# A change to a kernel

A Trainium2 kernel in raw Bass for eight cores. Each change is traced through the code before it is run; then its result is given, and at the end why.

## The inputs

From the reference program:

~~~python
D_MODEL = 1024
BATCH = 8
SEQ = 4096
DEPTH = 1
DEC_BATCH = 16
DEC_SEQ = 16
PAST_LEN = 2048
CHUNK = 64
N_Q_HEADS = 16
N_KV_HEADS = 2
HEAD_DIM = 64
Q_PER_KV = N_Q_HEADS // N_KV_HEADS
ATTN_WIDTH = N_Q_HEADS * HEAD_DIM
KV_WIDTH = N_KV_HEADS * HEAD_DIM
WINDOW = 128
WINDOW_CHUNKS = WINDOW // CHUNK
GMLP_WIDTH = 1024
GMLP_GROUPS = 4
GMLP_GROUP_DIM = GMLP_WIDTH // GMLP_GROUPS
GMLP_CHUNK = 128
NUM_BUCKETS = 32
MAX_DISTANCE = 128
D_FF = 2816
EPS = 1e-6
NEG_INF = -1e30
IN_WIDTH = ATTN_WIDTH + 2 * KV_WIDTH + 2 * GMLP_WIDTH + 2 * D_MODEL
SPLIT_POINTS = (ATTN_WIDTH,
                ATTN_WIDTH + KV_WIDTH,
                ATTN_WIDTH + 2 * KV_WIDTH,
                ATTN_WIDTH + 2 * KV_WIDTH + GMLP_WIDTH,
                ATTN_WIDTH + 2 * KV_WIDTH + 2 * GMLP_WIDTH,
                ATTN_WIDTH + 2 * KV_WIDTH + 2 * GMLP_WIDTH + D_MODEL)
def setup_inputs(seed: int = 0) -> dict:
    key = jax.random.key(seed)
    ks = jax.random.split(key, 24)
    f32 = jnp.float32
    def nrm(k, shape, scale):
        return jax.random.normal(k, shape, f32) * scale
    n_cache = min(WINDOW, PAST_LEN)
    return {
        'x_prompt': nrm(ks[0], (BATCH, SEQ, D_MODEL), 1.0),
        'x_sample': nrm(ks[1], (DEC_BATCH, DEC_SEQ, D_MODEL), 1.0),
        'cache_win_k': nrm(ks[2], (DEPTH, DEC_BATCH, n_cache, N_KV_HEADS, HEAD_DIM), 1.0),
        'cache_win_v': nrm(ks[3], (DEPTH, DEC_BATCH, n_cache, N_KV_HEADS, HEAD_DIM), 1.0),
        'rel_bias_table': nrm(ks[4], (NUM_BUCKETS, N_Q_HEADS), 0.5),
        'norm_gains': 1.0 + nrm(ks[5], (DEPTH, 6, D_MODEL), 0.05),
        'ffn1_w_gate': nrm(ks[6], (DEPTH, D_MODEL, D_FF), D_MODEL ** -0.5),
        'ffn1_w_up': nrm(ks[7], (DEPTH, D_MODEL, D_FF), D_MODEL ** -0.5),
        'ffn1_w_down': nrm(ks[8], (DEPTH, D_FF, D_MODEL), D_FF ** -0.5),
        'w_in': nrm(ks[9], (DEPTH, D_MODEL, IN_WIDTH), D_MODEL ** -0.5),
        'attn_sinks': nrm(ks[10], (DEPTH, N_Q_HEADS), 0.5),
        'gmlp_ln_g': 1.0 + nrm(ks[11], (DEPTH, GMLP_WIDTH), 0.05),
        'gmlp_ln_b': nrm(ks[12], (DEPTH, GMLP_WIDTH), 0.02),
        'gmlp_w_s': nrm(ks[13], (DEPTH, GMLP_GROUPS, GMLP_CHUNK, GMLP_CHUNK), GMLP_CHUNK ** -0.5),
        'gmlp_b_s': 1.0 + nrm(ks[14], (DEPTH, GMLP_GROUPS, GMLP_CHUNK), 0.05),
        'w_branch_attn': nrm(ks[15], (DEPTH, ATTN_WIDTH, D_MODEL), ATTN_WIDTH ** -0.5),
        'w_branch_gmlp': nrm(ks[16], (DEPTH, GMLP_WIDTH, D_MODEL), GMLP_WIDTH ** -0.5),
        'w_out': nrm(ks[17], (DEPTH, D_MODEL, D_MODEL), D_MODEL ** -0.5),
        'ffn2_w_gate': nrm(ks[18], (DEPTH, D_MODEL, D_FF), D_MODEL ** -0.5),
        'ffn2_w_up': nrm(ks[19], (DEPTH, D_MODEL, D_FF), D_MODEL ** -0.5),
        'ffn2_w_down': nrm(ks[20], (DEPTH, D_FF, D_MODEL), D_FF ** -0.5),
    }
~~~

## The kernel

This version passes the check below. Parts that the changes do not touch are left out, as marked.

~~~python
import math
from contextlib import ExitStack
import numpy as np
import concourse.bass as bass
import concourse.mybir as mybir
from concourse.bass_utils import run_bass_kernel_spmd
F32 = mybir.dt.float32
BF16 = mybir.dt.bfloat16
I32 = mybir.dt.int32
AF = mybir.ActivationFunctionType
ALU = mybir.AluOpType
D = 1024
DFF = 2816
INW = 5376
SEQ = 4096
TT = 512
NPT = SEQ // TT
EPS = 1e-6
NEG = -30000.0
NSLOT = 6
NCONV = 8
NPB = 3
MAGIC = float(0x5F3759DF)
SEMS = ("gate up sx silu act siluS actS sqo ym xd sq hb hT nw kcopy vcopy krows kvS gv gvS u uS kk vv kr "
        "q qcopy qcS sga sgb gelu ugelu down dpiece bn vn score neg expo es esx pv norm carry ga tga gb tgb sgS "
        "gvc gat gadd gm gatS gmS bg ba t1 t2 mg mS mgS vnS vp init lp ld dinit tsc bias0 bias1 kvo gvo yo").split()
SEMS += ["ring%d" % s for s in range(NSLOT)] + ["conv%d" % s for s in range(NCONV)]
SEMS += ["tr%d" % s for s in range(5)] + ["pt%d" % s for s in range(4)] + ["at0", "at1", "xl0", "xl1", "xm0", "xm1", "lnS", "xs"]
SEMS += ["xi%d" % s for s in range(4)] + ["xw%d" % s for s in range(4)] + ["wb%d" % s for s in range(NSLOT)] + ["rc%d" % s for s in range(NSLOT)]
class Marks:
    def __init__(self, known):
        self.known = known
        self.count = {}
        self.value = {}
    def up(self, name, *key, by=1):
        self.count[name] = self.count.get(name, 0) + by
        self.value[(name,) + key] = self.count[name]
        return by
    def at(self, name, *key):
        return self.known[(name,) + key] if self.known else 1
class Waits:
    def __init__(self, engine, marks, sems):
        self.engine, self.marks, self.sems = engine, marks, sems
        self.passed = {}
    def wait_ge(self, name, *key):
        v = self.marks.at(name, *key)
        if self.passed.get(name, 0) < v:
            self.engine.wait_ge(self.sems[name], v)
            self.passed[name] = v
def t5_bucket_np(rel):
    half = 16
    max_exact = 8
    ret = np.where(rel > 0, half, 0)
    n = np.abs(rel)
    nf = np.maximum(n, 1).astype(np.float32)
    large = max_exact + (np.log(nf / np.float32(max_exact)) / np.float32(math.log(128 / max_exact))
                         * np.float32(half - max_exact)).astype(np.int32)
    large = np.minimum(large, half - 1)
    return ret + np.where(n < max_exact, n, large)
def piece_list():
    ffn = [[], []]
    for f in (1, 2):
        for j in range(11):
            ffn[f - 1] += [("g%d" % f, j), ("u%d" % f, j)]
        ffn[f - 1] += [("d%d" % f, j) for j in range(11)]
    mix = []
    for nm in ("kv", "q", "gv", "ga", "gb", "u", "ba", "bg", "o"):
        mix += [(nm, j) for j in range(1 if nm == "kv" else 4)]
    return ffn[0] + mix + ffn[1]
PIECES = piece_list()
NPIECE = len(PIECES)
PER = 33
BASE = {"F1": 0, "M": PER, "F2": 2 * PER}
KV, QQ, GV, GA, GB, UU, BA, BG, OO = 0, 1, 5, 9, 13, 17, 21, 25, 29
def down_parts(j):
    if j < 5:
        return [(0, [4 * j + i for i in range(4)])]
    if j == 5:
        return [(0, [20, 21]), (1, [0, 1])]
    return [(1, [2 + 4 * (j - 6) + i for i in range(4)])]
class Stage:
    def __init__(self, ph, t):
        self.ph, self.t = ph, t
        self.first, self.last, self.samp = t == 0, t == NPT - 1, t == 0
        self.units = ["S", 1, 2, 3, 0] if self.samp else [0, 1, 2, 3]
        self.n = 5 if self.samp else 4
TILES = [(0, 1, 2, 3, 4, 5, 6, 7)]
def schedule():
    out = []
    for grp in TILES:
        out += [Stage("F1", t) for t in grp] + [Stage("M", t) for t in grp]
        out += [Stage("F2", t) for t in grp[-2:] + grp[:-2]]
    return out
SCHED = schedule()
def holder(k):
    done = [i for i in range(k) if SCHED[i].t % 2 == SCHED[k].t % 2]
    return done[-1] if done else None
def follower(k):
    after = [i for i in range(k + 1, len(SCHED)) if SCHED[i].t % 2 == SCHED[k].t % 2]
    return after[0] if after and SCHED[after[0]].t != SCHED[k].t else None
def fresh(k):
    return all(s.t != SCHED[k].t for s in SCHED[:k])
BATCHES = [(0, 8), (8, 16), (16, 22)]
def window(samp):
    n = 24 if samp else 16
    out = [("Q", 0), ("Q", 1), ("Q", 2), ("Q", 3), ("S", 0), ("Q", 4), ("Q", 5), ("S", 1), ("Q", 6), ("Q", 7), ("S", 2)]
    fill = []
    for half in range(2):
        fill += [("GV", 4 * half + tt) for tt in range(4)] + ([("GVS", half)] if samp else [])
    fill += [("GA", c) for c in range(8)] + [("GB", c) for c in range(8)]
    per = len(fill) / (n - 3)
    spent = 0
    for i in range(3, n):
        while fill and (spent < per * (i - 2) - 0.3 or i == n - 1):
            spent += 1
            out.append(fill.pop(0))
        out.append(("S", i))
        if samp and i >= 5:
            out.append(("P", i - 5))
        elif i % 2 and i >= 5:
            out += [("P", i - 5), ("P", i - 4)]
    if samp:
        out += [("U", 0), ("P", n - 5), ("U", 1), ("GE", 0), ("P", n - 4), ("U", 2), ("P", n - 3), ("U", 3), ("LN", 0),
                ("P", n - 2), ("U", 4), ("U", 5), ("P", n - 1), ("LN", 1), ("U", 6), ("U", 7), ("LN", 2)]
    else:
        out += [("U", 0), ("U", 1), ("GE", 0), ("U", 2), ("P", n - 4), ("P", n - 3), ("U", 3), ("U", 4), ("LN", 0), ("U", 5),
                ("P", n - 2), ("P", n - 1), ("LN", 1), ("U", 6), ("U", 7), ("LN", 2)]
    out += [("BA", 0), ("BA", 1), ("BA", 2), ("BA", 3), ("GT", 0), ("GT", 1), ("BA", 4), ("GT", 2), ("GT", 3), ("BA", 5),
            ("GT", 4), ("GT", 5), ("BA", 6), ("GT", 6), ("GT", 7), ("BA", 7)]
    return out + ([("GTS", 0)] if samp else [])
PLAN = {1: 5, 2: 5, 3: 5, 4: 5, 5: 5, 6: 4, 7: 4, 8: 4, 9: 4, 10: 4, 11: 4, 12: 5, 13: 4, 14: 4, 15: 4}
CONV_AT = [(k, 4 * n) for k in PLAN for n in range(PLAN[k])]
FILLS = {"Q": (QQ, "q", "qcopy"), "GA": (GA, "ga", "tga"), "GB": (GB, "gb", "tgb"), "U": (UU, "u", "ugelu")}
def build_program(known=None):
    nc = bass.Bass("TRN2", target_bir_lowering=False)
    marks = Marks(known)
    up = marks.up
    def din(name, shape, dt=F32):
        return nc.dram_tensor(name, list(shape), dt, kind="ExternalInput").ap()
    def dout(name, shape, dt=F32):
        return nc.dram_tensor(name, list(shape), dt, kind="ExternalOutput").ap()
    xp = din("xp", [SEQ, D])
    xs = din("xs", [32, D])
    ck = din("ck", [2, 128, 128])
# ... lines 145 to 147 left out
    W = {
# ... lines 149 to 167 left out
    wsc = nc.dram_tensor("wsc", [NPIECE, 128, 2048], BF16, kind="Internal").ap()
    xsc = nc.dram_tensor("xsc", [SEQ, D], F32, kind="Internal").ap()
    tsc = nc.dram_tensor("tsc", [16, 384], F32, kind="Internal").ap()
    with ExitStack() as es:
        def sb(name, shape, dt):
            return es.enter_context(nc.sbuf_tensor(name, list(shape), dt))
        ps = es.enter_context(nc.psum_tensor("ps", [128, 4096], F32))
# ... lines 175 to 186 left out
        biasT = sb("biasT", [128, 16, 256], F32)
        xbuf = sb("xbuf", [128, 2, 4, D], F32)
        xsb = sb("xsb", [32, D], F32)
        hTs = [sb("hT0", [128, 8, TT], BF16), sb("hT1", [128, 8, TT], BF16)]
        hTS = sb("hTS", [128, 8, 32], BF16)
        hbS = sb("hbS", [32, D], BF16)
        ring = sb("ring", [128, NSLOT, 2048], BF16)
        kT = sb("kT", [128, 640], BF16)
        kTS = sb("kTS", [128, 32], BF16)
        Vaug = sb("Vaug", [128, 5, 2, 65], BF16)
        VnewS = sb("VnewS", [16, 2, 2, 65], BF16)
        bufABC = sb("bufABC", [128, 24, TT], BF16)
        act = bufABC[:, 0:22, :]
        qT, AT, uT = bufABC[:, 0:8, :], bufABC[:, 8:16, :], bufABC[:, 16:24, :]
# ... lines 201 to 210 left out
        bufD = sb("bufD", [128, 4, D], BF16)
        bufE = sb("bufE", [128, 8, TT], BF16)
        vn, sgbT = bufD, bufE
        mT = bufD.rearrange("p a b -> p (a b)").rearrange("p (c t) -> p c t", c=8)
# ... lines 215 to 232 left out
        PT = sb("PT", [128, NPB, 8, 128], BF16)
# ... lines 234 to 259 left out
        S = {name: es.enter_context(nc.semaphore("s_" + name)) for name in SEMS}
        block = es.enter_context(nc.Block())
        def bank(k, b):
            b = b ^ (4 * (k % 2))
            return ps[:, b * 512:(b + 1) * 512]
        def bank2(k, b):
            b = b ^ (4 * (k % 2))
            return ps[:, b * 512:(b + 2) * 512]
        def x_of(st, u):
            return xsb[:, :] if u == "S" else xbuf[:, st.t % 2, u, :]
        def rows(u):
            return 32 if u == "S" else 128
        def col(u):
            return 4 if u == "S" else u
        def post_bank(half, u):
            if u == "S":
                return 5 if half else 0
            return u if half else 4 + u
        def post_buf(k, u):
            if u == "S":
                return postS
            if SCHED[k].ph == "M":
                return postM[:, u * 1024:(u + 1) * 1024]
            return (postD if u < 2 else postE)[:, (u % 2) * 1024:(u % 2 + 1) * 1024]
        def gv_of(u):
            return gvS_f if u == "S" else gvbuf[:, u, :]
        def slot_of(k, i):
            n = k * PER + i
            return n, n % NSLOT
        def use_pool(k):
            return k >= 3
        def pre_tag(k):
            return ("ln", k - 1) if k and SCHED[k - 1].ph == "M" else ("pre", k)
        def earlier(k, u):
            done = [i for i in range(k) if SCHED[i].t == SCHED[k].t]
            return done[-1] if done else None
        def swapped(k):
            p = holder(k)
            return p is not None and SCHED[p].t != SCHED[k].t
        def carry_of(k):
            return max(i for i in range(k) if SCHED[i].ph == "M")
        def groups(k):
            return 24 if SCHED[k].samp else 16
        def t1_buf(k, c):
            h = hTs[k % 2].rearrange("p a b -> p (a b)").bitcast(F32)
            return h[:, c * 512:(c + 1) * 512] if c < 4 else gvbuf[:, (c - 4) // 2, (c % 2) * 512:(c % 2 + 1) * 512]
        def sga_buf(k, c):
            return hTs[(k + 1) % 2][:, c, :]
        def npt(k):
            return 3 if SCHED[k].samp else 4
        def pt_buf(k, i):
            s = i % npt(k)
            return PT[:, s] if s < 3 else PTx
        def p_buf(k, i):
            s = i % npt(k)
            return Pb[:, s] if s < 3 else Pbx
        def u_bank(c):
            return (6, 7, 2, 3)[c % 4]
        def ba_banks(k):
            return (2, 3) if SCHED[k].samp else (2, 3, 4, 5)
        def group(k, i):
            qb, g = i // 4, i % 4
            if qb >= 4:
                s = qb - 4
                return dict(Q=16, s=s, qb=qb, g=g, lo=0, n=144)
            return dict(Q=128, s=None, qb=qb, g=g, lo=128 if SCHED[k].first and qb == 0 else 0, n=256)
        def piece_done(k, i):
            st = SCHED[k]
            last = st.units[-1]
            if st.ph != "M":
                if i < 22:
                    fc = i // 2 * 2 + 1
# ... lines 332 to 335 left out
            if i == KV:
                return ("kr", k) if st.samp or st.last else ("vv", k)
            if GV <= i < GA:
                return ("gvS", k, (i - GV) // 2) if st.samp else ("gv", k, 4 * ((i - GV) // 2) + 3)
            if i < OO:
                base, name = [(b, nm) for b, nm in ((QQ, "q"), (GA, "ga"), (GB, "gb"), (UU, "u"), (BA, "ba"), (BG, "bg")) if i >= b][-1]
                c = 2 * (i - base) + 1
                return ("sx", k, name, c) if st.samp else (name, k, c)
            return ("down", k, (i - OO) // 2, last) if (i - OO) % 2 else ("dpiece", k, i - OO)
        def conv_aps(i, dst):
            kind, j = PIECES[i]
            eight = dst.rearrange("p (kc n) -> p kc n", kc=8)
            if kind in ("g1", "u1", "g2", "u2", "ba", "bg"):
                return [(eight, W[kind][:, j * 256:(j + 1) * 256].rearrange("(kc p) n -> p kc n", p=128))]
            if kind in ("d1", "d2"):
                res, at = [], 0
                for half, fcs in down_parts(j):
                    r0, n = fcs[0] * 128, len(fcs)
                    res.append((dst[:, at:at + n * 512].rearrange("p (fc n) -> p fc n", fc=n),
                                W[kind][r0:r0 + n * 128, half * 512:(half + 1) * 512].rearrange("(fc p) n -> p fc n", p=128)))
                    at += n * 512
                return res
            if kind in ("o", "gv"):
                src = W["o"] if kind == "o" else W["win"]
                c0 = (j // 2) * 512 + (0 if kind == "o" else 2304)
                k0 = (j % 2) * 4
                return [(dst.rearrange("p (kc n) -> p kc n", kc=4),
                         src[:, c0:c0 + 512].rearrange("(kc p) n -> p kc n", p=128)[:, k0:k0 + 4, :])]
            win = W["win"]
            if kind == "q":
                res = []
                for lc in range(2):
                    for g in range(2):
                        col0 = (g * 8 + 2 * j + lc) * 64
                        res.append((eight[:, :, lc * 128 + g * 64:lc * 128 + (g + 1) * 64],
                                    win[:, col0:col0 + 64].rearrange("(kc p) n -> p kc n", p=128)))
                return res
            c0 = {"kv": 1024, "u": 1280, "ga": 3328, "gb": 4352}[kind] + j * 256
            return [(eight, win[:, c0:c0 + 256].rearrange("(kc p) n -> p kc n", p=128))]
        @block.tensor
        def tensor_program(e):
            w = Waits(e, marks, S)
            def piece(k, i):
                n, slot = slot_of(k, i)
                w.wait_ge(("ring%d" if k else "rc%d") % slot, n)
                return slot
            def begin(k, b):
                if k == 0:
                    return
                half, u = b // 4, b % 4
                w.wait_ge("ym", k - 1, half, u)
                if SCHED[k - 1].samp and b == 1:
                    w.wait_ge("ym", k - 1, 1, "S")
                if SCHED[k - 1].samp and b == 4:
                    w.wait_ge("ym", k - 1, 0, "S")
            def hT_ready(k):
                for u in SCHED[k].units:
                    w.wait_ge("hT", k, u)
# ... lines 394 to 415 left out
            def bias_init(n):
                w.wait_ge("bias%d" % (n // 4))
                if n < 2:
                    begin(1, 7 - n)
                else:
                    w.wait_ge("ld", "bias", n - 2)
                e.matmul(out=bank(1, 7 - n % 2), lhsT=jsb, rhs=(stmp if n // 4 else ustg)[:, n % 4, :], start=True,
                         stop=True).then_inc(S["lp"], up("lp", "bias", n))
            def fm_group(k, slot, lc, rhs, b, kc0=0):
                for kc in range(8):
                    ins = e.matmul(out=bank(k, b), lhsT=ring[:, slot, kc * 256 + lc * 128:kc * 256 + (lc + 1) * 128],
                                   rhs=rhs[:, kc, :], start=(kc == 0), stop=(kc == 7))
                return ins
            def fm_sample(k, slot, lc, rhs, b, c0):
                for kc in range(8):
                    ins = e.matmul(out=bank(k, b)[:, c0:c0 + 32],
                                   lhsT=ring[:, slot, kc * 256 + lc * 128:kc * 256 + (lc + 1) * 128],
                                   rhs=rhs[:, kc, :], start=(kc == 0), stop=(kc == 7))
                return ins
# ... lines 435 to 511 left out
            def scores(k, i):
# ... lines 513 to 529 left out
                w.wait_ge("qcopy", k, 2 * g + 1)
                if s is not None:
                    w.wait_ge("qcS", k)
                    w.wait_ge("ld", "end")
                for c in (2 * g, 2 * g + 1):
                    for kh in range(2):
                        r = slice(kh * 64, (kh + 1) * 64)
                        o = bank(k, set0 + kh)[0:Q, (c % 2) * 256:(c % 2 + 1) * 256]
                        if s is None:
                            q0 = gr["qb"] * 128
                            ins = e.matmul(out=o[:, lo:256], lhsT=qT[r, c, q0:q0 + 128], rhs=kT[r, q0 + lo:q0 + 256],
# ... lines 541 to 574 left out
            def mixer(k):
# ... lines 576 to 607 left out
                for kind, c in window(st.samp):
# ... lines 609 to 657 left out
                    elif kind in FILLS:
                        base, name, done = FILLS[kind]
                        b = u_bank(c) if kind == "U" else 6 + nfill % 2
                        if nfill < 2:
                            begin(k, b)
                        elif kind != "U" or c < 2:
                            w.wait_ge(*freed[nfill - 2])
                        elif c < 4:
# ... lines 666 to 672 left out
                        if st.samp:
                            if kind == "GA":
                                w.wait_ge("qcS", k)
                            elif kind == "U":
# ... lines 677 to 732 left out
            for k, st in enumerate(SCHED):
                if st.ph == "M":
                    mixer(k)
                else:
                    ffn(k)
        @block.scalar
        def scalar_program(e):
            w = Waits(e, marks, S)
            def x_ready(k, u):
                p = earlier(k, u) if u == "S" else holder(k)
                if p is None:
                    if u == "S":
                        w.wait_ge("xs")
                    elif k == 0:
                        w.wait_ge("xi%d" % u, 0)
                    else:
                        w.wait_ge("xl1", 1)
                elif u == "S" or SCHED[p].t == SCHED[k].t:
                    w.wait_ge("xd", p, u)
                else:
                    if SCHED[p].ph == "F2":
                        w.wait_ge("xl%d" % (SCHED[k].t % 2), k)
                    else:
                        w.wait_ge("xm%d" % (SCHED[k].t % 2), k, 3)
            def prenorm_sq(k, n, buf):
                st = SCHED[k]
                u = st.units[n]
                if k:
                    w.wait_ge("nw", pre_tag(k - 1), 0)
                x_ready(k, u)
                if n:
                    w.wait_ge("sq", k, st.units[n - 1])
                e.activation(out=buf[0:rows(u), :], in_=x_of(st, u), func=AF.Square,
                             scale=1.0 / 32, accum_out=ssq[0:rows(u), col(u):col(u) + 1]).then_inc(S["sq"], up("sq", k, u))
            def prenorm_scale(k):
                st = SCHED[k]
                w.wait_ge("nw", pre_tag(k), 11)
                for u in st.units:
                    e.activation(out=hbS[:, :] if u == "S" else hb[:, u, :], in_=x_of(st, u), func=AF.Copy,
                                 scale=rpre[0:rows(u), col(u):col(u) + 1]).then_inc(S["hb"], up("hb", k, u))
            def post_sq(k):
                st = SCHED[k]
                if k:
                    w.wait_ge("nw", ("post", k - 1), 0)
                last = None
                for half in range(2):
                    for u in st.units:
# ... lines 780 to 782 left out
                        e.activation(out=junk[0:rows(u), 0:512], in_=bank(k, post_bank(half, u))[0:rows(u), :], func=AF.Square,
                                     scale=1.0 / 32 if st.ph == "M" else 2.0 / 32, accum_out=pss[0:rows(u), half, col(u):col(u) + 1]).then_inc(S["sqo"], up("sqo", k, half, u))
                        last = (k, half, u)
            def ffn(k):
# ... lines 787 to 808 left out
            def exps(k, i):
# ... lines 810 to 815 left out
                elif i == 3 and SCHED[k - 1].samp:
                    w.wait_ge("xd", k - 1, "S")
                w.wait_ge("neg", k, i)
                for kh in range(2):
# ... lines 820 to 828 left out
            def mixer(k):
# ... lines 830 to 836 left out
                for kind, c in window(st.samp):
                    if kind == "S" or (kind, c) == ("U", 0):
                        for i in waiting:
                            exps(k, i)
                        waiting = [c] if kind == "S" else []
                        if kind == "S" and c >= groups(k) - SCHED[k + 1].n:
                            for u in SCHED[k - 1].units:
                                w.wait_ge("xd", k - 1, u)
                            prenorm_sq(k + 1, c - groups(k) + SCHED[k + 1].n, bufABC[:, 16:18, :].rearrange("p a b -> p (a b)"))
                    b = 6 + nfill % 2
# ... lines 847 to 861 left out
                    elif kind == "GE":
                        w.wait_ge("gvc", k, 9 if st.samp else 7)
                        for u in (0, 1, 2, 3, "S") if st.samp else (0, 1, 2, 3):
                            e.activation(out=gv_of(u), in_=gv_of(u), func=AF.Gelu).then_inc(S["gelu"], up("gelu", k, u))
                    elif kind in ("GA", "GB"):
                        a = kind.lower()
                        w.wait_ge(a, k, c)
# ... lines 869 to 878 left out
                    elif kind == "U":
                        if c == 0:
                            for u in SCHED[k - 1].units:
                                w.wait_ge("xd", k - 1, u)
                            w.wait_ge("sq", k + 1, SCHED[k + 1].units[-1])
                        w.wait_ge("u", k, c)
                        e.activation(out=uT[:, c, :], in_=bank(k, u_bank(c)), func=AF.Gelu).then_inc(S["ugelu"], up("ugelu", k, c))
                        if st.samp and c == 7:
                            w.wait_ge("sx", k, "u", 7)
                            e.activation(out=uTS.rearrange("p c t -> p (c t)"), in_=bank(k, 5)[:, 0:256], func=AF.Gelu).then_inc(
                                S["ugelu"], up("ugelu", k, "S"))
                    if kind in FILLS or kind in ("GV", "GVS"):
                        nfill += 1
                w.wait_ge("vn", k, 2)
# ... lines 893 to 902 left out
            for k, st in enumerate(SCHED):
                if st.ph == "M":
                    mixer(k)
                else:
                    ffn(k)
        @block.vector
        def vector_program(e):
# ... lines 910 to 929 left out
            def rstd_free(k):
                for u in SCHED[k].units:
                    w.wait_ge("sq", k, u)
                if k:
                    for u in SCHED[k - 1].units:
                        w.wait_ge("hb", k - 1, u)
            def prenorm_rstd(k):
                st = SCHED[k]
                rstd_free(k)
                e.tensor_scalar(out=nwv[:, 0:st.n], in0=ssq[:, 0:st.n], scalar1=EPS, scalar2=None,
                                op0=ALU.add).then_inc(S["nw"], up("nw", ("pre", k), 0))
                newton(("pre", k), rpre[:, 0:st.n], st.n)
            def prenorm_gain(k):
                st = SCHED[k]
                gi = {"F1": 0, "M": 1, "F2": 2}[st.ph]
                for u in st.units:
                    P = rows(u)
                    h = hTS[:, :, :] if u == "S" else hTs[k % 2][:, :, u * 128:(u + 1) * 128]
                    w.wait_ge("tr%d" % col(u), k)
                    w.wait_ge("dinit", "gcol")
                    e.tensor_tensor(out=h, in0=h, in1=gcol[:, gi, :].unsqueeze(2).to_broadcast([128, 8, P]),
                                    op=ALU.mult).then_inc(S["hT"], up("hT", k, u))
            def post_gain(k):
# ... lines 953 to 959 left out
                for half in range(2):
                    cols = slice(half * 512, (half + 1) * 512)
                    for u in st.units:
                        P = rows(u)
# ... lines 964 to 966 left out
            def post_rstd(k):
                n = SCHED[k].n
                e.scalar_tensor_tensor(out=nwv[:, 0:n], in0=pss[:, 0, 0:n], scalar=EPS if SCHED[k].ph == "M" else 4.0 * EPS,
                                       in1=pss[:, 1, 0:n], op0=ALU.add, op1=ALU.add).then_inc(
                    S["nw"], up("nw", ("post", k), 0))
                newton(("post", k), rpost[:, k % 2, 0:n], n)
            def post_add(k, units):
                st, par = SCHED[k], k % 2
                w.wait_ge("nw", ("post", k), 11)
                for u in units:
                    P = rows(u)
                    w.wait_ge("ym", k, 1, u)
                    e.scalar_tensor_tensor(out=x_of(st, u), in0=post_buf(k, u)[0:P, :], scalar=rpost[0:P, par, col(u):col(u) + 1],
                                           in1=x_of(st, u), op0=ALU.mult, op1=ALU.add).then_inc(S["xd"], up("xd", k, u))
            def init(step):
                if step == 0:
# ... lines 983 to 1008 left out
            def bias_init(n):
                w.wait_ge("lp", "bias", n)
                e.tensor_copy(out=biasT[:, 2 * n:2 * n + 2, :].rearrange("p h q -> p (h q)"), in_=bank(1, 7 - n % 2)).then_inc(
                    S["ld"], up("ld", "bias", n))
                if n == 7:
                    w.wait_ge("ld", "bias", 7)
                    e.memset(biasT[0:64, :, 192:256], NEG)
                    e.memset(biasT[64:128, :, 0:64], NEG).then_inc(S["ld"], up("ld", "mask"))
# ... lines 1017 to 1112 left out
            def gv_stats(k, u):
                P = rows(u)
                w.wait_ge("gelu", k, u)
                if u != 0:
                    w.wait_ge("bn", k, 3 if u == "S" else u - 1)
                for hh in range(2):
                    e.bn_stats(out=bnst[0:P, hh, :], in_=gv_of(u)[0:P, hh * 512:(hh + 1) * 512]).then_inc(
                        S["bn"], up("bn", k, u, hh))
                w.wait_ge("bn", k, u, 1)
                e.bn_aggr(out=mv5[0:P, col(u), :], in_=bnst[0:P, :, :].rearrange("p a b -> p (a b)")).then_inc(
                    S["bn"], up("bn", k, u))
            def gv_norm(k):
# ... lines 1125 to 1130 left out
                rstd_free(k + 1)
                e.tensor_scalar(out=nwv[:, :], in0=var[:, :], scalar1=EPS, scalar2=None,
                                op0=ALU.add).then_inc(S["nw"], up("nw", ("ln", k), 0))
                newton(("ln", k), rstd[:, :], 10)
# ... lines 1135 to 1241 left out
            e.memset(VnewS[:, :, :, 64:65], 1.0).then_inc(S["init"], up("init", "P"))
            prenorm_gain(0)
            for k, st in enumerate(SCHED):
                if st.ph == "M":
                    mixer(k)
                else:
                    ffn(k)
        @block.gpsimd
        def gpsimd_program(e):
            w = Waits(e, marks, S)
            def x_load(k):
                t = SCHED[k].t
                src = xp if fresh(k) else xsc
                e.dma_start(out=xbuf[:, t % 2, :, :],
                            in_=src[t * TT:(t + 1) * TT, :].rearrange("(tt p) d -> p tt d", p=128)).then_inc(
                    S["xl%d" % (t % 2)], up("xl%d" % (t % 2), k, by=16))
            def mixer(k):
                st = SCHED[k]
                for kind, c in window(st.samp):
                    if kind in ("GA", "GB"):
                        a = kind.lower()
                        w.wait_ge("t" + a, k, c)
                        e.tensor_scalar(out=sga_buf(k, c) if kind == "GA" else sgbT[:, c, :], in0=sgt[:, c % 2, :], scalar1=0.5,
                                        scalar2=0.5, op0=ALU.mult, op1=ALU.add).then_inc(S["s" + a], up("s" + a, k, c))
                    if (kind, c) == ("LN", 2):
                        w.wait_ge("nw", ("ln", k), 11)
                        if st.samp:
                            w.wait_ge("vnS", k, 2)
                        e.tensor_scalar(out=vn[:, 3, :], in0=gvbuf[:, 3, :], scalar1=mv5[:, 3, 0:1], scalar2=rln[:, 3:4],
                                        op0=ALU.subtract, op1=ALU.mult).then_inc(S["vp"], up("vp", k, 3))
                    elif kind == "GT":
                        w.wait_ge("gadd", k, c)
                        w.wait_ge("ugelu", k, c)
                        e.tensor_tensor(out=gmT[:, c, :], in0=stmp[:, c % 2, :], in1=uT[:, c, :], op=ALU.mult).then_inc(
                            S["gm"], up("gm", k, c))
                for c in range(8):
                    w.wait_ge("t1", k, c)
                    w.wait_ge("t2", k, c)
                    e.tensor_tensor(out=mT[:, c, :], in0=sgt[:, c % 2, :], in1=t1_buf(k, c), op=ALU.add).then_inc(
                        S["mg"], up("mg", k, c))
            def finish(k):
                st = SCHED[k]
                for u in st.units:
                    w.wait_ge("xd", k, u)
                    if u == "S":
                        e.dma_start(out=ys, in_=xsb[:, :]).then_inc(S["yo"], up("yo", k, u, by=16))
                    else:
                        r0 = st.t * TT + u * 128
                        e.dma_start(out=yp[r0:r0 + 128, :], in_=xbuf[:, st.t % 2, u, :]).then_inc(S["yo"], up("yo", k, u, by=16))
                n = follower(k)
                if n is not None:
                    w.wait_ge("yo", k, st.units[-1])
                    if not fresh(n):
                        for u in range(4):
                            w.wait_ge("xw%d" % u, earlier(n, 0))
                    x_load(n)
            for i in range(PER):
                slot = i % NSLOT
                if i >= NSLOT:
                    w.wait_ge(*piece_done(0, i - NSLOT))
                    w.wait_ge("wb%d" % slot, i - NSLOT)
                for d_ap, s_ap in conv_aps(i, ring[:, slot, :]):
                    e.dma_start(out=d_ap, in_=s_ap).then_inc(S["rc%d" % slot], up("rc%d" % slot, i, by=16))
                if i == 6:
                    x_load(1)
            convs = 0
            def convert(i):
                n = convs
                for d_ap, s_ap in conv_aps(i, wsc[i]):
                    c = n % NCONV
                    if n >= NCONV:
                        w.wait_ge("conv%d" % c, n - NCONV)
                    e.dma_start(out=d_ap, in_=s_ap).then_inc(S["conv%d" % c], up("conv%d" % c, n, by=16))
                    n += 1
                return n
            for k, st in enumerate(SCHED):
                if st.ph == "M" and use_pool(k):
                    mixer(k)
                for i in range(PER, NPIECE):
                    if CONV_AT[i - PER][0] == k:
                        if st.ph != "M":
                            w.wait_ge("gate", k, CONV_AT[i - PER][1])
                        convs = convert(i)
                if st.ph == "F2":
                    finish(k)
            w.wait_ge("yo", len(SCHED) - 1, 3)
# ... lines 1328 to 1330 left out
        def sync_program(e):
            w = Waits(e, marks, S)
            def init_load(out_ap, in_ap, slow=False, mark=None):
                if slow:
                    ins = e.dma_start(out=out_ap, in_=in_ap, allow_slow_non_contiguous=True)
                else:
                    ins = e.dma_start(out=out_ap, in_=in_ap)
                ins.then_inc(S["dinit"], up("dinit", *([mark] if mark else []), by=16))
            for tt in range(4):
                e.dma_start(out=xbuf[:, 0, tt, :], in_=xp[tt * 128:(tt + 1) * 128, :]).then_inc(
                    S["xi%d" % tt], up("xi%d" % tt, 0, by=16))
            e.dma_start(out=xsb[:, :], in_=xs).then_inc(S["xs"], up("xs", by=16))
            for i3 in range(3):
                init_load(gcol[:, i3, :], gains[2 * i3, :].rearrange("(kc p) -> p kc", p=128), slow=True, mark="gcol")
            def first_loads():
# ... lines 1346 to 1356 left out
                init_load(lbcol[:], lnb[0, :].rearrange("(kc p) -> p kc", p=128), slow=True)
                init_load(bsb.rearrange("p g i -> p (g i)"), bsd.to_broadcast([128, 512]))
                init_load(sink[:], sinks.to_broadcast([128, 16]))
                for s in range(2):
                    for g in range(4):
                        init_load(wsTs_f[16 * s:16 * s + 16, g, 16 * s:16 * s + 16], wsd[g, 0:16, 0:16].rearrange("i j -> j i"), slow=True)
                up("dinit", by=0)
            def table_out():
                w.wait_ge("ld", "tst")
                e.dma_start(out=tsc, in_=tst[:]).then_inc(S["tsc"], up("tsc", by=16))
            def bias_loads():
                w.wait_ge("tsc")
                for u in SCHED[0].units:
                    w.wait_ge("xd", 0, u)
                for h in range(2):
                    src = bass.AP(tensor=tsc.tensor, offset=h * 8 * 384, ap=[[1, 128], [384, 8], [1, 256]])
                    dst = (stmp[:, :, :] if h else ustg).rearrange("p c n -> p (c n)").rearrange("p (h q) -> p h q", h=8)
                    e.dma_start(out=dst, in_=src).then_inc(S["bias%d" % h], up("bias%d" % h, by=16))
            def swap_out(k, u):
                n = follower(k)
                if n is None or SCHED[k].ph == "F2":
                    return
                t = SCHED[k].t
                w.wait_ge("xd", k, u)
                r0 = t * TT + u * 128
                e.dma_start(out=xsc[r0:r0 + 128, :], in_=xbuf[:, t % 2, u, :]).then_inc(S["xw%d" % u], up("xw%d" % u, k, by=16))
            def swap_in(k, u):
                n = follower(k)
                if n is None or SCHED[k].ph == "F2":
                    return
                tn = SCHED[n].t
                w.wait_ge("xw%d" % u, k)
                r0 = tn * TT + u * 128
                e.dma_start(out=xbuf[:, tn % 2, u, :], in_=(xp if fresh(n) else xsc)[r0:r0 + 128, :]).then_inc(
                    S["xm%d" % (tn % 2)], up("xm%d" % (tn % 2), n, u, by=16))
            first_conv = [0] * (PER + 1)
            for i in range(PER, NPIECE):
                first_conv.append(first_conv[-1] + len(conv_aps(i, wsc[i])))
            def write_back(i):
                slot = i % NSLOT
                w.wait_ge("rc%d" % slot, i)
                e.dma_start(out=wsc[i], in_=ring[:, slot, :]).then_inc(S["wb%d" % slot], up("wb%d" % slot, i, by=16))
            def ring_load(k, i):
                if k >= len(SCHED):
                    return
                n, slot = slot_of(k, i)
                p = BASE[SCHED[k].ph] + i
                if p < PER:
                    w.wait_ge("wb%d" % (p % NSLOT), p)
                for c in range(first_conv[p], first_conv[p + 1]):
                    w.wait_ge("conv%d" % (c % NCONV), c)
                if n >= NSLOT:
                    w.wait_ge(*piece_done(*divmod(n - NSLOT, PER)))
                e.dma_start(out=ring[:, slot, :], in_=wsc[p]).then_inc(S["ring%d" % slot], up("ring%d" % slot, n, by=16))
            def hT_transposes(k):
                if k >= len(SCHED):
                    return
                st = SCHED[k]
                for u in st.units:
                    w.wait_ge("hb", k, u)
                    p = earlier(k, "S") if u == "S" else k - 2
                    if p is not None and p >= 0:
                        if SCHED[p].ph == "M" and u == "S":
                            w.wait_ge("sx", p, "u", 7)
                        elif SCHED[p].ph == "M":
                            w.wait_ge("mg", p, 7)
                        else:
                            w.wait_ge("sx" if SCHED[p].samp else "up", *((p, "u", 21) if SCHED[p].samp else (p, 21)))
                    if SCHED[k - 1].ph == "M" and u != "S" and k:
                        w.wait_ge("t1", k - 1, 7)
                    out = hTS[:, :, :] if u == "S" else hTs[k % 2][:, :, u * 128:(u + 1) * 128]
                    e.dma_start_transpose(out=out, in_=hbS[:, :] if u == "S" else hb[:, u, :]).then_inc(
                        S["tr%d" % col(u)], up("tr%d" % col(u), k, by=16))
            def P_transpose(k, i):
                Q = group(k, i)["Q"]
                s = i % npt(k)
                if i >= npt(k):
                    w.wait_ge("pv", k, i - npt(k))
                w.wait_ge("expo", k, i)
                e.dma_start_transpose(out=pt_buf(k, i)[:, :, 0:Q], in_=p_buf(k, i)[0:Q].rearrange("p a b -> p (a b)")).then_inc(
                    S["pt%d" % s], up("pt%d" % s, k, i, by=16))
            def A_transpose(k, qb):
                w.wait_ge("norm", k, 4 * qb + 3)
                if qb == 0:
                    for u in SCHED[k - 1].units:
                        w.wait_ge("xd", k - 1, u)
                out = ATS[:, :, (qb - 4) * 16:(qb - 3) * 16] if qb >= 4 else AT[:, :, qb * 128:(qb + 1) * 128]
                e.dma_start_transpose(out=out, in_=obuf[0:16 if qb >= 4 else 128, qb % 2, :, :].rearrange("p h d -> p (h d)")).then_inc(
                    S["at%d" % (qb % 2)], up("at%d" % (qb % 2), k, qb, by=16))
            def mixer(k):
                st = SCHED[k]
                n = groups(k)
                i = 0
                while i <= KV + NSLOT:
                    ring_load(k, i)
                    i += 1
                if st.samp:
                    for u in (0, 1):
                        w.wait_ge("xd", k - 1, u)
                    e.dma_start(out=lngS, in_=lng.to_broadcast([32, D])).then_inc(S["lnS"], up("lnS", 0, by=16))
                    e.dma_start(out=lnbS, in_=lnb.to_broadcast([32, D])).then_inc(S["lnS"], up("lnS", by=16))
                base = {"Q": QQ, "GA": GA, "GB": GB, "U": UU, "BA": BA}
                for kind, c in window(st.samp):
                    if kind == "S" and c < 4:
                        swap_out(k - 1, c)
                    elif kind == "S" and c < 8:
                        swap_in(k - 1, c - 4)
                    if (kind, c) == ("S", 1):
                        if st.samp:
                            w.wait_ge("krows", k)
                            e.dma_start(out=nks, in_=kvst[0:32, 0:128]).then_inc(S["kvo"], up("kvo", "nk", by=16))
                            e.dma_start(out=nvs, in_=kvst[0:32, 128:256]).then_inc(S["kvo"], up("kvo", "S", by=16))
                        elif st.last:
                            w.wait_ge("krows", k)
                            e.dma_start(out=wkp, in_=kvst[:, 0:128]).then_inc(S["kvo"], up("kvo", "wk", by=16))
                            e.dma_start(out=wvp, in_=kvst[:, 128:256]).then_inc(S["kvo"], up("kvo", "wv", by=16))
                    if kind == "S" and c:
                        P_transpose(k, c - 1)
                    elif (kind, c) == ("U", 0):
                        P_transpose(k, n - 1)
                    elif st.samp and (kind, c) == ("GT", 4):
                        w.wait_ge("vnS", k, 2)
                        e.dma_start(out=gvs, in_=gvS_o).then_inc(S["gvo"], up("gvo", by=16))
                    elif kind == "P" and c % 4 == 3:
                        A_transpose(k, c // 4)
                    p = -1
                    if kind in base and c % 2:
                        p = base[kind] + c // 2
                    elif (kind, c % 4) == ("GV", 3):
                        p = GV + c // 2
                    while i <= p + NSLOT and i < PER:
                        ring_load(k, i)
                        i += 1
                while i < PER:
                    ring_load(k, i)
                    i += 1
                hT_transposes(k + 1)
            hT_transposes(0)
            for k, st in enumerate(SCHED):
                if st.ph == "M":
                    mixer(k)
                    continue
                for i in range(PER):
                    if k == 0 and i == 2:
                        first_loads()
                    if k == 0 and i == 22:
                        table_out()
                    if k and i in (10, 11, 12, 13):
                        swap_out(k - 1, i - 10)
                    if k and i in (15, 17, 19, 21):
                        swap_in(k - 1, (i - 15) // 2)
                    if k == 1 and i == 12:
                        bias_loads()
                    if k == 0:
                        write_back(i)
                    else:
                        ring_load(k, i)
                    if i == (20 if k == 0 else 26):
                        hT_transposes(k + 1)
    return nc, marks
_CACHE = {}
def kernel(x_prompt, x_sample, cache_win_k, cache_win_v, rel_bias_table, norm_gains,
           ffn1_w_gate, ffn1_w_up, ffn1_w_down, w_in, attn_sinks, gmlp_ln_g, gmlp_ln_b,
           gmlp_w_s, gmlp_b_s, w_branch_attn, w_branch_gmlp, w_out,
           ffn2_w_gate, ffn2_w_up, ffn2_w_down):
    f = lambda a: np.ascontiguousarray(np.asarray(a, dtype=np.float32))
    if "nc" not in _CACHE:
        _CACHE["nc"] = build_program(build_program()[1].value)[0]
    nc = _CACHE["nc"]
# ... lines 1526 to 1538 left out
    }
    xp = f(x_prompt)
    xs = f(x_sample)
    ckk = f(cache_win_k[0]).reshape(16, 128, 128)
    cvv = f(cache_win_v[0]).reshape(16, 128, 128)
    in_maps = []
    for c in range(8):
        m = dict(shared)
        m["xp"] = xp[c]
        m["xs"] = np.ascontiguousarray(xs[2 * c:2 * c + 2].reshape(32, D))
        m["ck"] = np.ascontiguousarray(ckk[2 * c:2 * c + 2])
# ... lines 1550 to 1552 left out
    R = res.results
    y_prompt = np.stack([np.asarray(r["yp"]) for r in R], 0).astype(np.float32)
    y_sample = np.concatenate([np.asarray(r["ys"]).reshape(2, 16, D) for r in R], 0).astype(np.float32)
    win_k = np.stack([np.asarray(r["wkp"]).reshape(128, 2, 64) for r in R], 0)[None].astype(np.float32)
    win_v = np.stack([np.asarray(r["wvp"]).reshape(128, 2, 64) for r in R], 0)[None].astype(np.float32)
    new_k = np.concatenate([np.asarray(r["nks"]).reshape(2, 16, 2, 64) for r in R], 0)[None].astype(np.float32)
    new_v = np.concatenate([np.asarray(r["nvs"]).reshape(2, 16, 2, 64) for r in R], 0)[None].astype(np.float32)
    gv = np.concatenate([np.asarray(r["gvs"]).reshape(2, 16, D) for r in R], 0)[None].astype(np.float32)
    return (y_prompt, y_sample, win_k, win_v, new_k, new_v, gv)
~~~

## The check

Each version is built for the chip and then run in the instruction-level simulator with its race detector on. The run must end, and the outputs must be finite and agree with the reference within bounds. A version can fail by a data race, a semaphore race, a deadlock, NaN or inf, wrong values, a read of memory that it has not written, or a refusal by the build. The simulator fills memory that was never written with NaN and refuses most reads of bytes that still belong to an earlier tile.

## Change 1, to the kernel above

~~~diff
--- before.py
+++ after.py
@@ -372,6 +372,23 @@
                 return res
             c0 = {"kv": 1024, "u": 1280, "ga": 3328, "gb": 4352}[kind] + j * 256
             return [(eight, win[:, c0:c0 + 256].rearrange("(kc p) n -> p kc n", p=128))]
+        def swap_out(e, w, k, u):
+            n = follower(k)
+            if n is None or SCHED[k].ph == "F2":
+                return
+            t = SCHED[k].t
+            w.wait_ge("xd", k, u)
+            r0 = t * TT + u * 128
+            e.dma_start(out=xsc[r0:r0 + 128, :], in_=xbuf[:, t % 2, u, :]).then_inc(S["xw%d" % u], up("xw%d" % u, k, by=16))
+        def swap_in(e, w, k, u):
+            n = follower(k)
+            if n is None or SCHED[k].ph == "F2":
+                return
+            tn = SCHED[n].t
+            w.wait_ge("xw%d" % u, k)
+            r0 = tn * TT + u * 128
+            e.dma_start(out=xbuf[:, tn % 2, u, :], in_=(xp if fresh(n) else xsc)[r0:r0 + 128, :]).then_inc(
+                S["xm%d" % (tn % 2)], up("xm%d" % (tn % 2), n, u, by=16))
         @block.tensor
         def tensor_program(e):
             w = Waits(e, marks, S)
@@ -1257,9 +1274,13 @@
                     S["xl%d" % (t % 2)], up("xl%d" % (t % 2), k, by=16))
             def mixer(k):
                 st = SCHED[k]
+                for u in range(4):
+                    swap_out(e, w, k - 1, u)
                 for kind, c in window(st.samp):
                     if kind in ("GA", "GB"):
                         a = kind.lower()
+                        if kind == "GA" and c < 4:
+                            swap_in(e, w, k - 1, c)
                         w.wait_ge("t" + a, k, c)
                         e.tensor_scalar(out=sga_buf(k, c) if kind == "GA" else sgbT[:, c, :], in0=sgt[:, c % 2, :], scalar1=0.5,
                                         scalar2=0.5, op0=ALU.mult, op1=ALU.add).then_inc(S["s" + a], up("s" + a, k, c))
@@ -1372,23 +1393,6 @@
                     src = bass.AP(tensor=tsc.tensor, offset=h * 8 * 384, ap=[[1, 128], [384, 8], [1, 256]])
                     dst = (stmp[:, :, :] if h else ustg).rearrange("p c n -> p (c n)").rearrange("p (h q) -> p h q", h=8)
                     e.dma_start(out=dst, in_=src).then_inc(S["bias%d" % h], up("bias%d" % h, by=16))
-            def swap_out(k, u):
-                n = follower(k)
-                if n is None or SCHED[k].ph == "F2":
-                    return
-                t = SCHED[k].t
-                w.wait_ge("xd", k, u)
-                r0 = t * TT + u * 128
-                e.dma_start(out=xsc[r0:r0 + 128, :], in_=xbuf[:, t % 2, u, :]).then_inc(S["xw%d" % u], up("xw%d" % u, k, by=16))
-            def swap_in(k, u):
-                n = follower(k)
-                if n is None or SCHED[k].ph == "F2":
-                    return
-                tn = SCHED[n].t
-                w.wait_ge("xw%d" % u, k)
-                r0 = tn * TT + u * 128
-                e.dma_start(out=xbuf[:, tn % 2, u, :], in_=(xp if fresh(n) else xsc)[r0:r0 + 128, :]).then_inc(
-                    S["xm%d" % (tn % 2)], up("xm%d" % (tn % 2), n, u, by=16))
             first_conv = [0] * (PER + 1)
             for i in range(PER, NPIECE):
                 first_conv.append(first_conv[-1] + len(conv_aps(i, wsc[i])))
@@ -1457,10 +1461,6 @@
                     e.dma_start(out=lnbS, in_=lnb.to_broadcast([32, D])).then_inc(S["lnS"], up("lnS", by=16))
                 base = {"Q": QQ, "GA": GA, "GB": GB, "U": UU, "BA": BA}
                 for kind, c in window(st.samp):
-                    if kind == "S" and c < 4:
-                        swap_out(k - 1, c)
-                    elif kind == "S" and c < 8:
-                        swap_in(k - 1, c - 4)
                     if (kind, c) == ("S", 1):
                         if st.samp:
                             w.wait_ge("krows", k)
@@ -1502,9 +1502,9 @@
                     if k == 0 and i == 22:
                         table_out()
                     if k and i in (10, 11, 12, 13):
-                        swap_out(k - 1, i - 10)
+                        swap_out(e, w, k - 1, i - 10)
                     if k and i in (15, 17, 19, 21):
-                        swap_in(k - 1, (i - 15) // 2)
+                        swap_in(e, w, k - 1, (i - 15) // 2)
                     if k == 1 and i == 12:
                         bias_loads()
                     if k == 0:
~~~

### Trace

1. The hunks in order.
 - Hunk 1 adds `swap_out(e, w, k, u)` and `swap_in(e, w, k, u)` at the level above the engine programs. Bodies: xbuf to xsc, `xw0..3`; xp or xsc to xbuf, `xm0/xm1`.
 - Hunk 2, gpsimd `mixer`: four `swap_out(e, w, k - 1, u)` before the window loop, and `swap_in(e, w, k - 1, c)` at GA 0 to 3.
 - Hunk 3 deletes the sync-local definitions.
 - Hunk 4 deletes the calls at S 0..3 and S 4..7 in sync's `mixer`.
 - Hunk 5 rewrites the sync FFN calls with the new arguments, at i = 10..13 and 15, 17, 19, 21.

2. Names and operands. The new functions use `follower`, `SCHED`, `xsc`, `xbuf`, `xp`, `S`, `up`, `fresh` and `TT`, all bound before them. `e` and `w` are passed by each caller, and each engine program makes its own `Waits`. The DMAs are plain fp32 copies between DRAM and SBUF, which the Trainium skill allows from GpSimd (software descriptors) as from SP. No operand changes shape. This closes as legal.

3. Which stages call what. `TILES` has one group, so k = 0..7 are F1 with t = 0..7, k = 8..15 are M with t = 0..7, and k = 16..23 are F2 with t = 6, 7, 0, 1, 2, 3, 4, 5.
 - `follower`: k = 0 gives 2, k = 5 gives 7, k = 6 gives 8, k = 7 gives 9, k = 13 gives 15. k = 14 meets k = 16 with the same t = 6, so None. k = 15 likewise gives None.
 - Sync FFN calls, k = 1..7: swaps of stages 0..6. For k = 16, stage 15 has no follower. From k = 17 the stage before is F2, so they return.
 - Gpsimd mixer, k = 8..15 (`use_pool` is k >= 3, true for all): swaps of stages 7..13, and 14 returns.
 So 7 swaps stay on sync and 7 move to gpsimd. The set of swaps is unchanged.

4. Semaphore numbers. Question: does a semaphore that two engine programs now increment still get correct wait values? `Marks.up` does `self.count[name] = self.count.get(name, 0) + by` and records that running count as the value for the key. The count therefore follows the order in which the Python code is traced, not the order of execution. The programs stand in the order tensor, scalar, vector, gpsimd, sync, so gpsimd is traced before sync.
 - Before the change every `xw` and `xm` increment came from sync alone, in schedule order: stage 0 had `xw0` = 16, stage 6 had 112, stage 7 had 128.
 - After it, gpsimd is traced first. `xw0` for stage 7 becomes 16, for stage 8 it is 32, and for stage 13 it is 112. Sync then continues: stage 0 becomes 128, stage 1 is 144, stage 6 is 224.
 `kernel` builds twice, `build_program(build_program()[1].value)`. The second build reads these same values through `at`, since both builds trace in the same order. The second pass does not repair the order.

5. First trip at run time. Sync in k = 1:
 - i = 10: `swap_out(e, w, 0, 0)` waits `xd(0, 0)`, which stage 0 supplies, then issues the store with +16 on `xw0`.
 - i = 11..13 do the same on `xw1..3`.
 - i = 15: `swap_in(e, w, 0, 0)` runs `w.wait_ge("xw%d" % u, k)` for stage 0, which is now `xw0 >= 128`. The semaphore holds 16.
 The other 112 must come from all seven gpsimd stores of stages 7..13.

6. Can gpsimd supply them meanwhile? Its first swap is in `mixer(8)`: `swap_out(e, w, 7, u)` waits `xd(7, u)`, the end of F1 on tile 7. Gpsimd also reaches k = 8 only after the conversions of k = 1..7, each guarded by `w.wait_ge("gate", k, CONV_AT[i - PER][1])`.
 - Sync is blocked at k = 1, i = 15 before `ring_load(1, 15)`. Piece (1, 15) has n = 48, slot 0. TensorE waits for it through `w.wait_ge(("ring%d" if k else "rc%d") % slot, n)`. Only `ring_load` on sync increments `ring0`.
 - So stage 1 stops short of the up piece j = 7 (index 15), and the gate of index 16 (piece 16) is not reached. Gpsimd's fifth conversion of k = 1 waits on gate 16, as `PLAN[1]` is 5 and the entries are 0, 4, 8, 12, 16. Lines of `ffn` are left out, but the missing ring piece alone stops stage 1, and `xd(7, u)` comes six stages later.
 The circle is closed: sync waits for gpsimd stores of M stages, gpsimd waits for later F1 work, and that work waits for sync.

7. `xm` as a separate count. Gpsimd traces followers 9..15. The even ones 10, 12, 14 give `xm0` 3 x 4 x 16 = 192. Sync's follower 2, u = 3, then records 256. ScalarE's `x_ready(2, u)` has holder 0 with another tile and phase F1, so it waits `xm0` for (2, 3), that is 256, where the first load would bring only 64. This is a second unmeetable wait, behind the first.

8. Could a wait pass too early before that? The low values belong to gpsimd stages 7..13, for instance `xw0 >= 16` for stage 7, and to ScalarE waits for k = 9 and later. These lie behind stage 7, so none is reached. Two queues on one semaphore would also be doubtful in the M stages, but the run never gets there.

9. Removed sync code in the M stages. The `xd(k-1, u)` waits taken there in `swap_out` no longer advance sync's `passed`, yet `A_transpose` at qb 0 states its own `xd` waits, as does the `lngS` load for units 0 and 1. No order is lost that matters ahead of the failure.

10. Weighing. The new operands and the set of swaps are sound. The decisive fault is that trace-order counting now numbers gpsimd's later increments before sync's earlier ones, so `xw0 >= 128` is demanded when only 16 can be present. It is met on every schedule at k = 1, i = 15, ahead of the `xm` error and any semaphore race in the M stages. It rests on gpsimd being traced before sync, which is the written order. The forecast is a hang.

Verdict before the run: it deadlocks (chance of passing: 3 in 100).

### Result

The version deadlocked.

~~~text
DeadlockException: Deadlock detected!
simulate(): machine quiescent with 5 timeline(s) still parked — deadlock:
  Core 0: PE waits for SP, SP waits for PL, PL waits for PE.
  Core 0: PE is stuck at I-1353 (EventSemaphore, just before kernel.py:443): s_ring0 (Sem174) is 32 and must be >= 48. SP I-29468 (DMACopy, kernel.py:1414) would add 16, but comes 4 instructions after I-29464, where SP is stuck; 123 more instructions would add to it.
  Core 0: SP is stuck at I-29464 (EventSemaphore, just before kernel.py:390): s_xw0 (Sem209) is 16 and must be >= 128. PL I-28379 (DMACopy, kernel.py:382) would add 16, but comes 94 instructions after I-28285, where PL is stuck; 12 more instructions would add to it.
  Core 0: PL is stuck at I-28285 (EventSemaphore, just before kernel.py:1335): s_gate (Sem100) is 37 and must be >= 39. PE I-1372 (Matmult, kernel.py:443) would add 1, but comes 19 instructions after I-1353, where PE is stuck; 314 more instructions would add to it.
  Core 0: ACT is stuck at I-19075 (EventSemaphore, just before kernel.py:816): s_gate (Sem100) is 37 and must be >= 38. PE I-1372 (Matmult, kernel.py:443) would add 1, but comes 19 instructions after I-1353, where PE is stuck; 314 more instructions would add to it.
  Core 0: DVE is stuck at I-22866 (EventSemaphore, just before kernel.py:1047): s_up (Sem101) is 36 and must be >= 37. PE I-1362 (Matmult, kernel.py:443) would add 1, but comes 9 instructions after I-1353, where PE is stuck; 315 more instructions would add to it.
~~~

## Trying a fix

Steps 4 to 6 found this fault. SP's `s_xw0` 16 against 128 is step 4's numbering of stage 0 behind seven GpSimd stores. `s_ring0` 32 against 48 is piece (1, 15), and PL's `s_gate` 37 against 39 is the gate wait of step 6.

~~~diff
--- before.py
+++ after.py
@@ -380,5 +380,5 @@
             w.wait_ge("xd", k, u)
             r0 = t * TT + u * 128
-            e.dma_start(out=xsc[r0:r0 + 128, :], in_=xbuf[:, t % 2, u, :]).then_inc(S["xw%d" % u], up("xw%d" % u, k, by=16))
+            e.dma_start(out=xsc[r0:r0 + 128, :], in_=xbuf[:, t % 2, u, :]).then_inc(S["xw%d" % u], 16)
         def swap_in(e, w, k, u):
             n = follower(k)
@@ -389,5 +389,11 @@
             r0 = tn * TT + u * 128
             e.dma_start(out=xbuf[:, tn % 2, u, :], in_=(xp if fresh(n) else xsc)[r0:r0 + 128, :]).then_inc(
-                S["xm%d" % (tn % 2)], up("xm%d" % (tn % 2), n, u, by=16))
+                S["xm%d" % (tn % 2)], 16)
+        for k in range(len(SCHED)):
+            n = follower(k)
+            if n is not None and SCHED[k].ph != "F2":
+                for u in range(4):
+                    up("xw%d" % u, k, by=16)
+                    up("xm%d" % (SCHED[n].t % 2), n, u, by=16)
         @block.tensor
         def tensor_program(e):
~~~

Stage 0 gets `xw0` 16 again and follower 2 gets `xm0` 64, with keys unchanged. GpSimd's first increments follow `xd(7, u)`, hence sync's earlier waits, so the shared semaphores stay ordered. The risk is a hidden one: sync no longer waits `xd(k-1, u)` before `P_transpose(k, 3)`, and the buffer behind `PTx` stands on left-out lines. That leaves a moderate chance of a data race. Chance of passing: 77 in 100.

The patched version stopped with an error in the simulator.

~~~text
RuntimeError: Attempt to update semaphore #209 s_xw0 in software dma but it must start at 0 and instead its value is 112
~~~

### A second try, on top of the first

The first fault's deadlock message is gone, but the patch fell short: it kept one semaphore for two kinds of queue. The message says that a software DMA may update `s_xw0` only if the semaphore starts at 0, and finds 112. That 112 is seven stores of 16, sync's hardware DMAs for stages 0 to 6. The next update is GpSimd's store of stage 7, set off by the line `swap_out(e, w, k - 1, u)` that the change added to the GpSimd `mixer`. `xm0` and `xm1` have the same slip: sync fills them for followers 2 to 8, GpSimd for 9 to 15. A repair has to give GpSimd its own four store and two load semaphores and send every wait to the right one. Renaming inside `wait_ge` also covers waits on left-out lines, if any. Separate semaphores also make each queue's trace order its execution order, so the counting loop can go.

~~~diff
--- before.py
+++ after.py
@@ -28,4 +28,8 @@
 SEMS += ["tr%d" % s for s in range(5)] + ["pt%d" % s for s in range(4)] + ["at0", "at1", "xl0", "xl1", "xm0", "xm1", "lnS", "xs"]
 SEMS += ["xi%d" % s for s in range(4)] + ["xw%d" % s for s in range(4)] + ["wb%d" % s for s in range(NSLOT)] + ["rc%d" % s for s in range(NSLOT)]
+SEMS += ["pxw%d" % s for s in range(4)] + ["pxm0", "pxm1"]
+def queue_sem(name, *key):
+    step = {"xw": 1, "xm": -1}.get(name[:2])
+    return "p" + name if step is not None and SCHED[key[0] + step].ph == "M" else name
 class Marks:
     def __init__(self, known):
@@ -44,4 +48,5 @@
         self.passed = {}
     def wait_ge(self, name, *key):
+        name = queue_sem(name, *key)
         v = self.marks.at(name, *key)
         if self.passed.get(name, 0) < v:
@@ -380,5 +385,6 @@
             w.wait_ge("xd", k, u)
             r0 = t * TT + u * 128
-            e.dma_start(out=xsc[r0:r0 + 128, :], in_=xbuf[:, t % 2, u, :]).then_inc(S["xw%d" % u], 16)
+            name = queue_sem("xw%d" % u, k)
+            e.dma_start(out=xsc[r0:r0 + 128, :], in_=xbuf[:, t % 2, u, :]).then_inc(S[name], up(name, k, by=16))
         def swap_in(e, w, k, u):
             n = follower(k)
@@ -388,12 +394,7 @@
             w.wait_ge("xw%d" % u, k)
             r0 = tn * TT + u * 128
+            name = queue_sem("xm%d" % (tn % 2), n)
             e.dma_start(out=xbuf[:, tn % 2, u, :], in_=(xp if fresh(n) else xsc)[r0:r0 + 128, :]).then_inc(
-                S["xm%d" % (tn % 2)], 16)
-        for k in range(len(SCHED)):
-            n = follower(k)
-            if n is not None and SCHED[k].ph != "F2":
-                for u in range(4):
-                    up("xw%d" % u, k, by=16)
-                    up("xm%d" % (SCHED[n].t % 2), n, u, by=16)
+                S[name], up(name, n, u, by=16))
         @block.tensor
         def tensor_program(e):
~~~

Stages 0 to 6 stay on `xw` and followers 2 to 8 on `xm`; stages 7 to 13 and followers 9 to 15 use the new six, which start at 0. The numbers above suggest that `xw0` is semaphore 209, and six more after the list should stay under 256. What remains is the removed sync wait for `xd(k-1, u)` before `P_transpose(k, 3)`, whose target may share storage on left-out lines. Chance of passing: 79 in 100.

The patched version passed the check.

The pass confirms the split: each queue feeds its own `xw`/`pxw` and `xm`/`pxm` semaphores, and every swap stays where the change put it. The race forecast before `P_transpose(k, 3)`, a guess at left-out lines, did not show. The renaming in `wait_ge` is needed by the printed waits in `swap_in`, `x_ready` and `finish`. Whether a left-out line also waits on these semaphores is not shown. The patched version was not run on a chip.

## Why change 1 failed

`Marks.up` numbers waits in the order the programs are traced, while a semaphore counts in execution order. In the passing kernel sync alone issued the swaps, in schedule order, so the two agreed. Moving the stores to GpSimd also broke a second rule, which the first try's run met once the numbering was mended: the simulator lets a software DMA update a semaphore only if that semaphore starts at 0. The Trainium skill's DMA page asks for the same: a DMA's semaphore is dedicated and is 0 at its first DMA use.

A chip would hang on change 1 as well: the waits are real instructions in a closed cycle, and the Trainium skill's page on debugging hangs lists an unsatisfiable set of semaphore waits as a cause.

The trace in hindsight. The forecast was right. Step 4 decided it, with the trace-order count, and steps 5 and 6 closed the cycle. Recounted: gate 16 is the 39th, after 22 in stage 0, and piece (1, 15) is the third load counted on `ring0`.

Step 7's 256 against 64 follows from the code but was not run; in the patched version follower 2 waits for its own 64.

Step 8's doubt about two queues on one semaphore pointed to the right place. The first try argued that the increments were ordered, and the run stopped on another ground: a software DMA may not start on a semaphore that already holds a count. Step 2 checked the DMAs' operands but not this. Step 6 touched the left-out `ffn`; the message confirms it.

To carry over. When increments of a semaphore move to another engine in a kernel that numbers its waits by a running count at trace time, check that the trace order of all issuing engines matches the order in which they run. If the move takes DMAs from a hardware queue to GpSimd's software queue, give them semaphores of their own that start at 0, and point every wait at the right one.
